# A change to a kernel

A Trainium2 kernel in Tile. Each change is traced through the code before it is run; then its result is given, and at the end why.

## The inputs

From the reference program:

~~~python
D_MODEL = 1024
BATCH = 1
SEQ = 2048
DEPTH = 1
N_GROUPS = 4
GROUP_WIDTH = D_MODEL // N_GROUPS
HEADS_PER_GROUP = 4
HEAD_DIM = GROUP_WIDTH // HEADS_PER_GROUP
DIFF_QK_DIM = HEAD_DIM // 2
D_FF = 4 * D_MODEL
CHUNK = 64
Q_BLOCK = 128
CONV_WIDTH = 4
NORM_EPS = 1e-6
IN_WIDTHS = (GROUP_WIDTH,) * 4 + (GROUP_WIDTH,) * 3 + (GROUP_WIDTH,) * 4 + (HEADS_PER_GROUP,) + (GROUP_WIDTH,) * 4 + (HEADS_PER_GROUP,) * 2
IN_COLS = 15 * GROUP_WIDTH + 3 * HEADS_PER_GROUP
kernel_name = "hybrid_parallel_groups_hgrn2_diff_fox_mlstm"
_drawn_inputs = setup_inputs
def setup_inputs(seed: int = 0) -> dict:
    key = jax.random.key(seed)
    ks = jax.random.split(key, 24)
    D, G, H, L = D_MODEL, GROUP_WIDTH, HEADS_PER_GROUP, DEPTH
    nrm = jax.random.normal
    f32 = jnp.float32
    return {
        "x": nrm(ks[0], (BATCH, SEQ, D), f32),
        "c": nrm(ks[1], (BATCH, D), f32),
        "w_ada": nrm(ks[2], (L, D, 6 * D), f32) * 0.5 * D ** -0.5,
        "b_ada": 0.01 * nrm(ks[3], (L, 6 * D), f32),
        "norm_mix_gain": 1.0 + 0.05 * nrm(ks[4], (L, D), f32),
        "norm_ff_gain": 1.0 + 0.05 * nrm(ks[5], (L, D), f32),
        "w_in": nrm(ks[6], (L, D, IN_COLS), f32) * D ** -0.5,
        "w_out": nrm(ks[7], (L, D, D), f32) * D ** -0.5,
        "hg_lb_logits": 0.5 * nrm(ks[8], (L, G), f32),
        "hg_norm_gain": 1.0 + 0.05 * nrm(ks[9], (L, HEAD_DIM), f32),
        "diff_qn_gain": 1.0 + 0.05 * nrm(ks[10], (L, DIFF_QK_DIM), f32),
        "diff_kn_gain": 1.0 + 0.05 * nrm(ks[11], (L, DIFF_QK_DIM), f32),
        "diff_lambda": 0.1 * nrm(ks[12], (L, 4, DIFF_QK_DIM), f32),
        "diff_sub_gain": 1.0 + 0.05 * nrm(ks[13], (L, HEAD_DIM), f32),
        "fox_qn_gain": 1.0 + 0.05 * nrm(ks[14], (L, HEAD_DIM), f32),
        "fox_kn_gain": 1.0 + 0.05 * nrm(ks[15], (L, HEAD_DIM), f32),
        "fox_f_bias": jnp.linspace(1.0, 4.0, H, dtype=f32)[None, :] + 0.01 * nrm(ks[16], (L, H), f32),
        "mlstm_conv": nrm(ks[17], (L, CONV_WIDTH, 2 * G), f32) * CONV_WIDTH ** -0.5,
        "mlstm_i_bias": 0.01 * nrm(ks[18], (L, H), f32),
        "mlstm_f_bias": jnp.linspace(3.0, 6.0, H, dtype=f32)[None, :] + 0.01 * nrm(ks[19], (L, H), f32),
        "w_ff1": nrm(ks[20], (L, D, D_FF), f32) * D ** -0.5,
        "w_ff2": nrm(ks[21], (L, D_FF, D), f32) * D_FF ** -0.5,
    }
def setup_inputs(seed=0):
    import zlib
    import numpy as np
    out = dict(_drawn_inputs(seed))
    spreads = {}
    factors = {'b_ada': 3.581,
     'norm_mix_gain': 4.061,
     'hg_norm_gain': 8.0,
     'diff_qn_gain': 8.0,
     'diff_kn_gain': 8.0,
     'diff_lambda': 5.894,
     'diff_sub_gain': 36.481,
     'fox_qn_gain': 21.798,
     'fox_kn_gain': 23.573,
     'mlstm_i_bias': 200.0,
     'norm_ff_gain': 8.0,
     'mlstm_conv': 3.647}
    for name, (base, spread) in spreads.items():
        noise = np.random.default_rng([zlib.crc32(name.encode()), seed]).standard_normal(out[name].shape)
        drawn = base * np.exp(spread * noise) if base else spread * noise
        out[name] = __import__('jax').numpy.asarray(drawn.astype(out[name].dtype))
    for name, factor in factors.items():
        out[name] = (out[name] * factor).astype(out[name].dtype)
    return out
~~~

## The kernel

This version passes the check below. Parts that the changes do not touch are left out, as marked.

~~~python
from collections import deque
from contextlib import ExitStack
import concourse.bass as bass
import concourse.tile as tile
from concourse import mybir
from concourse._compat import with_exitstack
from concourse.masks import make_identity
F32 = mybir.dt.float32
F32R = mybir.dt.float32r
BF16 = mybir.dt.bfloat16
U8 = mybir.dt.uint8
AF = mybir.ActivationFunctionType
ALU = mybir.AluOpType
AX = mybir.AxisListType
PSUM = bass.MemoryType.PSUM
DRAM = bass.MemoryType.DRAM
P = 128
S = 2048
D = 1024
# ... lines 20 to 22 left out
HD = 64
DQ = 32
DFF = 4096
CT = 512
NC = S // CT
TB = CT // P
# ... lines 29 to 38 left out
class Slots:
    def __init__(self, tiles, name=""):
        self.tiles = list(tiles)
        self.free_ = deque(range(len(self.tiles)))
        self.name = name
        self.low = len(self.tiles)
    def get(self):
        if not self.free_:
            raise RuntimeError(f"no slot left in {self.name}")
        i = self.free_.popleft()
        self.low = min(self.low, len(self.free_))
        return i
    def put(self, *idx):
        self.free_.extend(idx)
    def __getitem__(self, i):
        return self.tiles[i]
@with_exitstack
def hybrid_block(ctx: ExitStack, tc: tile.TileContext, a: dict, out: bass.AP, dbg: dict):
    nc = tc.nc
    cnt = [0]
    def nm(s):
        cnt[0] += 1
        return f"{s}_{cnt[0]}"
# ... lines 62 to 64 left out
    cp = ctx.enter_context(tc.tile_pool(name="const", bufs=1))
    sm = ctx.enter_context(tc.tile_pool(name="small", bufs=2))
    wp = ctx.enter_context(tc.tile_pool(name="weights", bufs=1))
    dr = ctx.enter_context(tc.tile_pool(name="scratch", bufs=1, space=DRAM))
    pp = ctx.enter_context(tc.tile_pool(name="psum", bufs=1, space=PSUM))
    ap = ctx.enter_context(tc.tile_pool(name="arena", bufs=1))
    NFA, NFB, NLS, NST, KST = dbg.get("mem", (14, 18, 15, 4, 2))
    AR = ap.tile([P, (28 + NLS) * 512], F32R, name="AR")
    LW = NFA * 512 + NFB * 520
    AF_ = ap.tile([P, max(LW + NST * KST * WCOLS, 17408)], F32, name="AF")
    hTh = AR[:, 0:4096].rearrange("p (k t) -> p k t", k=KT)
    hTl = AR[:, 4096:8192].rearrange("p (k t) -> p k t", k=KT)
    def cutup(arena, w0, n, w):
        return Slots([arena[:, w0 + i * w:w0 + (i + 1) * w] for i in range(n)])
# ... lines 79 to 83 left out
    FA = cutup(AF_, 0, NFA, CT)
    FB = cutup(AF_, NFA * 512, NFB, 520)
# ... lines 86 to 88 left out
        w = tw[0]
        tw[0] += n
        assert tw[0] <= LW
        return AF_[:p, w:w + n]
    banks = [pp.tile([P, 512], F32, name=f"bank{i}") for i in range(8)]
    rings = dbg.get("st", (2, 2, 1, 3, 0))
# ... lines 95 to 100 stand in the diff
        s.put(i)
        return s[i]
    def small(shape, tag, bufs=2, dtype=F32):
        return sm.tile(shape, dtype, tag=tag, name=nm(tag), bufs=bufs)
    ident = cp.tile([P, P], F32, name="ident")
    make_identity(nc, ident)
    identb = cp.tile([P, P], BF16, name="identb")
    nc.gpsimd.tensor_copy(identb, ident)
    ones = cp.tile([P, P], F32, name="ones")
# ... lines 110 to 112 left out
    cols = cp.tile([P, 96], F32, name="cols")
# ... lines 114 to 119 left out
    pst = ps("R")
    nc.tensor.transpose(pst[:, :64], rows1, ident[:64, :64])
    nc.vector.tensor_copy(cols[:, 0:64], pst[:, :64])
    cact = cp.tile([P, KT], F32, name="cact")
# ... lines 124 to 126 left out
    nc.vector.reciprocal(ce, ce)
    nc.vector.tensor_mul(cact, cols[:, R_C:R_C + 8], ce)
    whi = Slots([wp.tile([P, KT, WCOLS], F32R, name=f"whi{i}") for i in range(2)])
    wlo = Slots([wp.tile([P, KT, WCOLS], F32R, name=f"wlo{i}") for i in range(2)])
    def ring(s):
        i = s.get()
        s.put(i)
        return s[i]
    def soon(key):
        return tc.high_priority(dbg.get("soon", {}).get(key, 0))
    def split_w(r, h, l, e=None):
        if (e or dbg.get("hi", "act")) == "act":
            nc.scalar.activation(h, r, AF.Copy)
# ... lines 140 to 142 left out
    def load_w(pieces, n, stage=raws):
        h, l = ring(whi), ring(wlo)
        step = stage[0].shape[1] // n
        for k0 in range(0, KT, step):
            ks = slice(k0, k0 + step)
# ... lines 148 to 160 left out
    def ada_first(g):
        po = ps("S")
# ... lines 163 to 183 left out
        pm = ps("R")
# ... lines 185 to 190 left out
    def newton(o, ss, inv_n, n):
        ms = small([P, 32], "nw_ms")[:, :n]
# ... lines 193 to 200 left out
    def prep_load(c):
        xs = []
        for tb in range(TB):
# ... lines 204 to 211 left out
        for tb, pair in enumerate(xs):
# ... lines 213 to 218 left out
        for tb, pair in enumerate(xs):
# ... lines 220 to 224 left out
    x0 = prep_load(0)
# ... lines 226 to 310 left out
    bones = cp.tile([P, P], F32, name="bones")
# ... lines 312 to 319 left out
    maskn = cp.tile([P, P], BF16, name="maskn")
# ... lines 321 to 324 left out
    maskp = cp.tile([P, P], BF16, name="maskp")
    nc.gpsimd.tensor_copy(maskp, tmpm2)
    NR = H * TB
    blk = cp.tile([NR, TB], F32, name="blk")
    nc.vector.tensor_reduce(blk, ident[:NR, :NR].rearrange("p (h b) -> p b h", b=TB), AX.X, ALU.add)
    hsel = cp.tile([NR, H], F32, name="hsel")
    nc.vector.tensor_reduce(hsel, ident[:NR, :NR].rearrange("p (h b) -> p h b", b=TB), AX.X, ALU.add)
    lmask = {}
    lms = [setup_tile(P, 64) for _ in range(2)]
    lm1s = setup_tile(P, 64)
    nc.vector.memset(lm1s, 1.0)
    for m in (1, 2, 4, 8, 16):
        nb = P // (2 * m)
        t1, t2, t3 = (t.rearrange("p (b m) -> p b m", m=m) for t in (lm1s, *lms))
        nc.gpsimd.affine_select(t2, t1, pattern=[[-2 * m, nb], [0, m]], compare_op=ALU.is_ge, fill=0.0, base=0,
                                channel_multiplier=1)
        nc.gpsimd.affine_select(t3, t2, pattern=[[2 * m, nb], [0, m]], compare_op=ALU.is_ge, fill=0.0, base=m - 1,
                                channel_multiplier=-1)
        lm = cp.tile([P, 64], U8, name=f"lmask{m}")
        nc.gpsimd.tensor_copy(lm, lms[1])
        lmask[m] = lm
    def positions():
        for c in range(NC):
            pi_, pr = FA[0][0:1, :].bitcast(mybir.dt.int32), FA[1 + c % 2][0:1, :]
            nc.gpsimd.iota(pi_, pattern=[[1, CT]], base=c * CT, channel_multiplier=0)
            nc.vector.tensor_copy(pr, pi_)
            for u in range(2):
                nc.sync.dma_start(kD_d[c][u][384:388, :].rearrange("(o g) t -> o g t", o=1),
                                  pr.unsqueeze(1).broadcast_to([1, H, CT]))
# ... lines 354 to 356 left out
        for h in range(H):
            nc.vector.memset(slr[:, h * 1024:(h + 1) * 1024], SLOPES[h])
        for c in range(NC):
            for u in range(2):
                nc.sync.dma_start(qB_d[c][u][P:P + 4, :].rearrange("(o g) t -> o (g t)", o=1), negr)
# ... lines 362 to 371 stand in the diff
        nc.vector.memset(fsum, 0.0)
        mprev = small([P, H], "mprev", 3)
        nc.vector.memset(mprev, 0.0)
        mstate = [mprev]
        gz = [None] * NC
        def store_y(k, c, src, scale=None):
            hi, lo = ring(KS), ring(KS)
            if scale is None:
                nc.scalar.activation(hi, src, AF.Copy)
                nc.vector.tensor_sub(lo, src, f32(hi))
            else:
                nc.scalar.activation(hi, src, AF.Copy, scale=scale)
# ... lines 384 to 386 left out
            if "yT" in dbg:
                nc.sync.dma_start(dbg["yT"][k * P:(k + 1) * P, c * CT:(c + 1) * CT], f32(hi))
        def dense_cm(W, j):
            h, l = W
            o = ps("D")
# ... lines 392 to 397 left out
        def dense_tm(W, tb, n, hT=(hTh, hTl)):
            h, l = W
            hTh, hTl = hT
            o = ps("D")
            t = slice(tb * P, (tb + 1) * P)
# ... lines 403 to 417 left out
        def logsig(o, x, n):
            e = small([P, n], f"lsg{n}")
# ... lines 420 to 423 left out
        def tok(i, w):
            return FB[i][:, :TB * w].rearrange("p (b w) -> p b w", w=w)
        def rotate(xs, k, pt):
            o = ps(pt)
            for tb in range(TB):
                nc.tensor.transpose(o[:, tb * P:(tb + 1) * P], FB[xs[tb][k // 4]][:, (k % 4) * P:(k % 4 + 1) * P], ident)
            return o
        def modulate(o, hi, lo, g, sh):
            f = FB.get()
            with soon("b"):
                nc.scalar.activation(FB[f][:, :512], o, AF.Identity, scale=g, bias=sh)
            nc.vector.tensor_copy(hi, FB[f][:, :512])
            nc.gpsimd.tensor_tensor(lo, FB[f][:, :512], f32(hi), ALU.subtract)
# ... lines 437 to 443 stand in the diff
            for pair in xs:
                FB.put(*pair)
            for u in range(2):
                us = slice(u * 4, u * 4 + 4)
                nc.sync.dma_start(hh_d[c][:, us], f32(hTh[:, us]))
                nc.sync.dma_start(hl_d[c][:, us], f32(hTl[:, us]))
        def dense_norm(c0, gw, st):
# ... lines 451 to 453 left out
            st["ss"] = ss = small([P, TB, ng], f"qss{gw}")
            for tb in range(TB):
                o = dense_tm(W, tb, G)
                zz = FB[z[tb // 2]][:, (tb % 2) * G:(tb % 2 + 1) * G]
                with soon("b"):
                    nc.scalar.activation(zz, o[:, :G], AF.Copy)
                sq = FB.get()
                nc.scalar.activation(FB[sq][:, :G], zz, AF.Square)
                nc.vector.tensor_reduce(ss[:, tb, :], FB[sq][:, :G].rearrange("p (g w) -> p g w", w=gw), AX.X, ALU.add)
                FB.put(sq)
                yield
        def normed(st, gw, each):
# ... lines 466 to 468 left out
            r = small([P, TB, ng], f"qrs{gw}")
            newton(r.rearrange("p t g -> p (t g)"), ss.rearrange("p t g -> p (t g)"), 1.0 / gw, TB * ng)
            for u in range(2):
                g = slice(u * hg, (u + 1) * hg)
                zr = FB.get()
                for i in range(2):
                    zz = FB[z[i]][:, :CT].rearrange("p (b g w) -> p b g w", b=2, w=gw)[:, :, g, :]
                    nc.gpsimd.tensor_tensor(FB[zr][:, i * G:(i + 1) * G].rearrange("p (b w g) -> p b g w", b=2, w=gw), zz,
                                            r[:, 2 * i:2 * i + 2, g].unsqueeze(3).broadcast_to([P, 2, hg, gw]), ALU.mult)
                yield
                o = ps("R")
                for tb in range(TB):
                    nc.tensor.transpose(o[:, tb * P:(tb + 1) * P], tok(zr, P)[:, tb], ident)
                each(u, o)
                FB.put(zr)
                yield
            FB.put(*z)
        def split(o, gain):
            hi, lo = ring(KS), ring(KS)
            with soon("b"):
                nc.scalar.activation(hi, o, AF.Copy, scale=gain)
# ... lines 490 to 507 left out
        def load_head(c, srcs):
            res = []
# ... lines 510 to 528 left out
                o = ps("S")
# ... lines 530 to 551 left out
        def inverse(zc):
# ... lines 553 to 560 left out
            res = []
# ... lines 562 to 569 left out
        def pv(pls, J, kv, vi, oT, h):
            po = ps("O")
            nsb = 2 * J + 2
            for m in range(nsb // 2):
                last = m == nsb // 2 - 1
                o = ps("T")
                for u in range(2):
                    sb = 2 * m + u
                    for tb in range(2):
                        if last and u == 1 and tb == 0:
                            continue
                        e, _ = pls[tb][sb // 4]
# ... lines 582 to 609 left out
        def fox_rot(c, dk, st):
            def each(u, o):
                hi, lo = split(o, col(R_FK) if dk else gfq)
                A, B = (kA_d, kB_d) if dk else (qA_d, qB_d)
# ... lines 614 to 627 left out
            o = ps("R")
# ... lines 629 to 650 left out
        def fox_attn(c):
            oT = [FA.get(), FA.get()]
            zc = small([P, H * TB], "att_zc", 3)
            for h in range(H):
# ... lines 655 to 659 left out
                for j2 in range(2):
                    J = 2 * c + j2
                    pls = []
                    for tb in range(2):
                        t = slice((2 * j2 + tb) * P, (2 * j2 + tb + 1) * P)
# ... lines 665 to 667 left out
                        pls.append(scores(mm, 2 * J + tb, zc[:, zi:zi + 1]))
                        yield
                    yield from pv(pls, J, kv, 2, oT, h)
                    for pl in pls:
                        FA.put(*[e for e, _ in pl])
                    yield
                QS.put(*q)
                for row in kv:
                    LS.put(*row)
            for j, rz in enumerate(inverse(zc)):
                sg = FA.get()
                nc.sync.dma_start(FA[sg], sg_d[c][j])
                nc.gpsimd.tensor_tensor(FA[oT[j]], FA[oT[j]], FA[sg], ALU.mult)
                FA.put(sg)
                nc.vector.tensor_tensor(FA[oT[j]], FA[oT[j]], rz, ALU.mult)
                store_y(4 + j, c, FA[oT[j]])
            FA.put(*oT)
        def diff_rot(c, dk, st):
            def each(u, o):
                hi, lo = split(o, col(R_DK) if dk else gdq)
                d = (kD_d if dk else qD_d)[c][u]
                for i, part in enumerate((hi, hi, lo) if dk else (hi, lo, hi)):
                    nc.sync.dma_start(d[i * P:(i + 1) * P], part)
            yield from normed(st, DQ, each)
        def diff_attn(c):
            oT = [FA.get(), FA.get()]
            zc = small([P, H * TB], "att_zc", 3)
            for h in range(H):
# ... lines 696 to 700 left out
                for j2 in range(2):
                    J = 2 * c + j2
                    pls = []
                    for tb in range(2):
                        t = slice((2 * j2 + tb) * P, (2 * j2 + tb + 1) * P)
                        zi = h * TB + 2 * j2 + tb
                        two, z = [], (zc[:, zi:zi + 1], small([P, 1], "att_z1", 4))
                        for m in range(2):
                            mm = [(QS[q[m]][0:97, t], lambda p, m=m: LS[kv[p][m]][0:97])]
                            two.append(scores(mm, 2 * J + tb, z[m]))
                            yield
# ... lines 712 to 721 stand in the diff
                    for pl in pls:
                        FA.put(*[e for e, _ in pl])
                    yield
                QS.put(*q)
                for row in kv:
                    LS.put(*row)
            for j, rz in enumerate(inverse(zc)):
                x = FA[oT[j]]
                nc.vector.tensor_tensor(x, x, rz, ALU.mult)
                sq = FA.get()
                r = FA[sq]
                nc.scalar.activation(r, x, AF.Square)
                o = ps("T")
                nc.tensor.matmul(o, bones, r, start=True, stop=True)
                nc.vector.tensor_scalar(r, o, 1.0 / HD, EPS, ALU.mult, ALU.add)
                nc.scalar.activation(r, r, AF.Ln)
                nc.scalar.activation(r, r, AF.Exp, scale=-0.5)
                nc.vector.scalar_tensor_tensor(x, x, gsub, r, ALU.mult, ALU.mult)
# ... lines 740 to 749 stand in the diff
                for e in range(2):
                    rw = slice(e * HD, (e + 1) * HD)
                    rhs = FB[r][rw, rt]
                    if m:
# ... lines 754 to 759 stand in the diff
        def mlstm_gates(c):
            g = gz[c]
            lx = small([P, TB, 4], "mlx")
            nc.vector.tensor_copy(lx, g[:, :, 8:12])
            lf = small([P, TB * 4], "mlf")
            logsig(lf, lx.rearrange("p t h -> p (t h)"), TB * 4)
            o = ps("R")
            nc.tensor.matmul(o[:, :16], triu, lf, start=True, stop=True)
            bm = small([P, 32], "mbm")
            nc.vector.tensor_copy(bm[:, 0:16], o[:, :16])
            v = small([P, TB, 4], "mv")
            nc.vector.tensor_sub(v, g[:, :, 4:8], bm[:, 0:16].rearrange("p (t h) -> p t h", h=4))
            o = ps("R")
# ... lines 773 to 777 left out
            o = ps("R")
            nc.tensor.transpose(o[:, :16], cmr, ident[:16, :16])
            FB.put(f)
            nc.vector.tensor_copy(bm[:, 16:32], o[:, :16])
            o = ps("R")
            nc.tensor.matmul(o[:, :32], elast, bm, start=True, stop=True)
            lst = small([P, 32], "mlst")
            nc.vector.tensor_copy(lst, o[:, :32])
            gt = small([P, TB, 4], "m_g")
            gl = small([P, TB, 4], "m_gl")
            ex = small([P, 4, TB, 4], "m_ex")
            for tb in range(TB):
                s4 = slice(tb * 4, tb * 4 + 4)
                c4 = slice(16 + tb * 4, 16 + tb * 4 + 4)
# ... lines 792 to 794 left out
                mn = small([P, H], "mprev", 3)
# ... lines 796 to 802 left out
            wx = small([P, 4, TB, 4], "m_wx")
            nc.scalar.activation(wx, ex, AF.Exp)
            return v, gt, wx
        def mlstm_dense(c, j, st):
            W = win2(O_MQ + j * P, O_MK + j * P)
            st["x"] = []
            for blk in range(2):
# ... lines 810 to 814 left out
                with soon("b"):
                    nc.scalar.activation(xe[:, 3:3 + CT], o, AF.Copy)
                nc.vector.tensor_copy(halo[:, r, :], xe[:, CT:CT + 3])
                st["x"].append(xi)
                yield
            W = win2(O_MV + j * P, O_MO + j * P)
            vv, og = st["vo"] = FB.get(), FB.get()
            for tb in range(TB):
                o = dense_tm(W, tb, G)
                d = tok(vv, 130)[:, tb].rearrange("p (h w) -> p h w", w=65)
                with soon("b"):
                    nc.scalar.activation(d[:, :, 0:HD], o[:, :P].rearrange("p (h w) -> p h w", w=HD), AF.Copy)
                    nc.gpsimd.memset(d[:, :, HD:HD + 1], 1.0)
                    nc.vector.tensor_copy(tok(og, P)[:, tb], o[:, P:G])
                yield
        def mlstm(c, j, st):
            if j == 0:
                gates_of[c] = mlstm_gates(c)
            v, gt, wx = gates_of[c]
            hs = slice(2 * j, 2 * j + 2)
            vv, og = st["vo"]
            qk = []
            for blk in range(2):
# ... lines 838 to 843 left out
                for t in range(1, 4):
                    nc.vector.scalar_tensor_tensor(y, xe[:, t:t + CT], col(R_CV + 4 * t + r), y, ALU.mult, ALU.add)
                s = FB[si][:, :CT]
                sigmoid(s, y)
                if blk == 0:
                    nc.vector.scalar_tensor_tensor(y, y, HD ** -0.5, s, ALU.mult, ALU.mult)
                else:
                    nc.gpsimd.tensor_tensor(y, y, s, ALU.mult)
                FB.put(xi, si)
                qk.append(yi)
                yield
            q, kc = qk
            kt = FB.get()
            o = ps("R")
# ... lines 858 to 864 stand in the diff
                dg, dd = FB.get(), FB.get()
                nc.gpsimd.tensor_tensor(FB[dg][:, :512].rearrange("p (b h t) -> p b h t", h=2, t=P),
                                        ident.unsqueeze(1).unsqueeze(1).broadcast_to([P, 2, 2, P]),
                                        gt[:, 2 * t2:2 * t2 + 2, hs].unsqueeze(3).broadcast_to([P, 2, 2, P]), ALU.mult)
                po = ps("R")
                nc.tensor.matmul(po, ones, FB[dg][:, :512], start=True, stop=False)
                nc.tensor.matmul(po, identb, maskp.unsqueeze(1).broadcast_to([P, H, P]), start=False, stop=True)
                for i, tb in enumerate(tbs):
                    for e in range(2):
                        cs = slice((2 * i + e) * P, (2 * i + e + 1) * P)
# ... lines 875 to 920 stand in the diff
            store_y(6 + j, c, o)
            FB.put(q, kc, kt, vv, og, hT)
            yield
        def hgrn_dense(c, j, st):
            W = win2(O_HF + j * P, O_HQ + j * P)
            st["fq"] = []
            for blk in range(2):
                o = dense_cm(W, blk)
                st["fq"].append(FB.get())
                with soon("b"):
                    nc.scalar.activation(FB[st["fq"][blk]][:, :CT], o, AF.Copy)
                yield
            W = win2(O_HI + j * P, O_HG + j * P)
            vv, gg = st["vg"] = FB.get(), FB.get()
            for tb in range(TB):
                o = dense_tm(W, tb, G)
                with soon("b"):
                    nc.scalar.activation(tok(vv, P)[:, tb], o[:, :P], AF.Copy)
                    nc.vector.tensor_copy(tok(gg, P)[:, tb], o[:, P:G])
                yield
        def hgrn(c, j, st):
            f_, qq = st["fq"]
            vv, gg = st["vg"]
            kk, t_, bb = FB.get(), FB.get(), FB.get()
            f, e, t, l = FB[f_][:, :CT], FB[kk][:, :CT], FB[t_][:, :CT], FB[bb][:, :CT]
# ... lines 946 to 952 left out
            nc.vector.tensor_scalar(e, e, nomlb[:, j:j + 1], omlb[:, j:j + 1], ALU.mult, ALU.add)
            for tb in range(TB):
                cs = slice(tb * P, (tb + 1) * P)
                nc.vector.tensor_tensor_scan(l[:, cs], ones, t[:, cs], 0.0, ALU.mult, ALU.add)
            FB.put(t_, f_)
# ... lines 958 to 960 left out
            FB.put(gs)
            yield
            dec = small([P, TB], "h_dec")
            qe, kd, kt = FB.get(), FB.get(), FB.get()
            nc.scalar.activation(FB[qe][:, :CT], FB[bb][:, :CT], AF.Exp)
            nc.vector.tensor_copy(dec, tok(qe, P)[:, :, P - 1])
            nc.gpsimd.tensor_mul(FB[qe][:, :CT], FB[qe][:, :CT], FB[qq][:, :CT])
            nc.gpsimd.tensor_tensor(tok(kd, P), tok(bb, P)[:, :, P - 1:P].broadcast_to([P, TB, P]), tok(bb, P),
                                    ALU.subtract)
            nc.scalar.activation(FB[kd][:, :CT], FB[kd][:, :CT], AF.Exp)
            nc.gpsimd.tensor_mul(FB[kd][:, :CT], FB[kd][:, :CT], FB[kk][:, :CT])
            o = ps("R")
            for tb in range(TB):
                nc.tensor.transpose(o[:, tb * P:(tb + 1) * P], FB[kd][:, tb * P:(tb + 1) * P], ident)
            nc.scalar.activation(FB[kt][:, :CT], o, AF.Copy)
# ... lines 976 to 985 stand in the diff
                    x = FB[i][:, :CT].rearrange(how, w=2, m=m, b=nb)
                    return x[:, 0], x[:, 1]
                x = FB.get()
                xl, xr = halves(x, lay)
                bl_, br_ = halves(bb)
                r = bl_[:, :, :, m - 1:m].broadcast_to([P, TB, nb, m])
                nc.gpsimd.tensor_tensor(xl, r, bl_, ALU.subtract)
                nc.gpsimd.tensor_tensor(xr, br_, r, ALU.subtract)
# ... lines 994 to 1040 stand in the diff
            nc.gpsimd.tensor_tensor(ov, ov, r.unsqueeze(2).broadcast_to([P, TB * 2, HD]), ALU.mult)
            nc.gpsimd.tensor_tensor(FB[oo][:, :CT], FB[oo][:, :CT], FB[gg][:, :CT], ALU.mult)
            o = ps("R")
            for tb in range(TB):
                nc.tensor.transpose(o[:, tb * P:(tb + 1) * P], tok(oo, P)[:, tb], ident)
            store_y(j, c, o, scale=col(R_HG))
            FB.put(kk, bb, qq, vv, gg, qe, kt, oo, *at)
            yield
        gate1 = []
        def gate_rows(s, dst):
            for u in range(2):
                dg = FB.get()
                o = ps("R")
# ... lines 1054 to 1057 left out
                nc.scalar.activation(dst[u], o, AF.Copy)
                FB.put(dg)
        def w_out_dense(c, st, u):
# ... lines 1061 to 1072 left out
            xs = [FB.get() for _ in range(TB)]
            st["x"].append(xs)
            for tb in range(TB):
                t0 = c * CT + tb * P
                nc.sync.dma_start(FB[xs[tb]][:, :512], a["x"][0, t0:t0 + P, u * 512:(u + 1) * 512])
            for n in range(2):
                W = load_w([(0, a["w_out"][0][:, u * 512 + n * G:u * 512 + (n + 1) * G])], G)
                ns = slice(n * G, (n + 1) * G)
                for tb in range(TB):
                    o = dense_tm(W, tb, G, st["h"])
                    f = FB.get()
                    with soon("b"):
                        nc.vector.tensor_tensor(FB[f][:, :G], o[:, :G], FB[gate1[u]][:, ns], ALU.mult)
                    x = FB[xs[tb]][:, ns]
                    nc.gpsimd.tensor_add(x, x, FB[f][:, :G])
                    FB.put(f)
                    if n == 1:
                        nc.sync.dma_start(x1_d[c * TB + tb][:, u * 512:(u + 1) * 512], FB[xs[tb]][:, :512])
                    yield
        def second_norm(c, st):
            xs = list(zip(*st["x"]))
# ... lines 1094 to 1109 left out
        def weave(*gens):
            gens = [[g, n, 0.0] for g, n in gens if g is not None]
# ... lines 1112 to 1123 left out
        def with_ada(gen, n):
            for i, _ in enumerate(gen):
                if 2 <= i < 2 + n:
                    b = next(ada_blocks, None)
                    if b is not None:
                        f = [FB.get() for _ in range(3)]
                        ada(b, FB[f[0]][:, :G], [FB[q][:, :512] for q in f[1:]])
                        FB.put(*f)
                yield
        ada_blocks = iter(range(8, 24))
        left = []
        def strand_b():
            rest = None
            xs = x0
            for c in range(NC):
                yield from weave((prep(c, xs), 4), (rest, 4))
# ... lines 1140 to 1142 left out
                yield from dense_norm(O_FK, HD, fk)
                yield from weave((fox_values(c), 4), (fox_rot(c, True, fk), 4))
                yield from weave((dense_norm(O_FQ, HD, fq), 4), (forget(c), 2))
# ... lines 1146 to 1149 left out
                if c + 1 < NC:
                    xs = prep_load(c + 1)
                yield from dense_norm(O_DQ, DQ, dq)
                if c + 1 < NC:
                    prep_norm(xs)
                rest = then(diff_rot(c, False, dq), lambda c=c: qkv_done[c].__setitem__(1, True))
            w, nrest = 0, 4
            for c in range(NC):
                for u in range(4):
                    us = slice(u * 2, u * 2 + 2)
                    nc.sync.dma_start(f32(hTh[:, us]), hh_d[c][:, us])
                    nc.sync.dma_start(f32(hTl[:, us]), hl_d[c][:, us])
                for dense, tail, j in ((mlstm_dense, mlstm, 0), (mlstm_dense, mlstm, 1), (hgrn_dense, hgrn, 0),
# ... lines 1163 to 1169 stand in the diff
                    st = {}
                    yield from weave((w_out_dense(w, st, 0), 8), (rest, nrest))
                    yield from w_out_dense(w, st, 1)
                    rest, nrest = second_norm(w, st), 9
                    w += 1
            left.append((rest, st["h"][0] is hTh))
# ... lines 1176 to 1186 left out
        cost = {"a": dbg.get("ratio", 1.0), "b": 1.0}
        while live:
            s = min(live, key=lambda q: done[q])
            try:
                if dbg.get("pri") == s:
                    with tc.high_priority(dbg.get("prio")):
# ... lines 1193 to 1203 left out
        lows = {"FA": FA.low, "FB": FB.low, "LS": LS.low, "steps": done}
    if dbg.get("stop") == "mix":
        return lows
    HT = S // 2
    HB = HT // P
    rest, low = left[0]
# ... lines 1210 to 1214 left out
    rr = Slots([AR[:, 16384 + 1024 * i:16384 + 1024 * (i + 1)].rearrange("p (j t) -> p j t", j=2) for i in range(4)])
    rf = Slots([AF_[:, 512 * i:512 * (i + 1)] for i in range(4)])
    gate2 = AF_[:, 2048:3072]
    stage = Slots([AF_[:, 3072 + 1024 * i:4096 + 1024 * i] for i in range(3)])
    X = Slots([AF_[:, 6144 + 1024 * i:7168 + 1024 * i] for i in range(3)])
    acc = AF_[:, 9216:9216 + HB * D].rearrange("p (t n) -> p t n", n=D)
# ... lines 1221 to 1250 left out
        for tb in range(TB):
# ... lines 1252 to 1314 left out
~~~

## The check

Each version is built for the chip and then run in the instruction-level simulator with its race detector on. The run must end, and the outputs must be finite and agree with the reference within bounds. A version can fail by a data race, a semaphore race, a deadlock, NaN or inf, wrong values, a read of memory that it has not written, or a refusal by the build. The simulator fills memory that was never written with NaN and refuses most reads of bytes that still belong to an earlier tile. Tile gives a tile its slot at its first write; tiles of one tag take their slots in the order in which the code first writes them, while other ready work may be reordered; a deadlock over slots is found when the kernel is built. The race detector takes semaphore waits and drains, with what follows from them, as order. Queue order serves between TensorE's matmuls and transposes, except in the row-tile case below; on another engine it does not order a compute instruction's write after an earlier compute instruction's read, whatever the distance. It also counts as data races, when nothing orders them, two engines on one PSUM bank and 32-partition quadrant, reads included; two matmuls from different row tiles of one tiling mode into one bank and quadrant; and two Pool instructions in which different Q7 cores both read or both write the same 16 partitions, the cores being counted from each operand's start partition. A wait on an engine's compute instruction covers its earlier compute instructions. Most reads of SBUF or PSUM bytes last written under another tensor's name are refused, padding included.

## Change 1, to the kernel above

~~~diff
--- before.py
+++ after.py
@@ -95,6 +95,7 @@
     psl = {}
     for tag, n, b in zip("STODR", rings, (sum(rings[:i]) for i in range(5))):
         psl[tag] = Slots(banks[b:b + n]) if n else psl["D"]
+    psl["O"] = Slots([b[:, i * 256:(i + 1) * 256] for b in psl["O"].tiles for i in range(2)])
     def ps(tag):
         s = psl[tag]
         i = s.get()
@@ -362,10 +363,12 @@
                 nc.sync.dma_start(qD_d[c][u][384:388, :].rearrange("(o g) t -> o (g t)", o=1),
                                   slr[:, u * 2048:(u + 1) * 2048])
     if True:
-        Cst = cp.tile([P, 2, 2, 65], F32, name="Cst")
-        nc.vector.memset(Cst, 0.0)
-        Hst = cp.tile([P, 2, 2, HD], F32, name="Hst")
-        nc.vector.memset(Hst, 0.0)
+        cst, hst = [], []
+        for j in range(2):
+            cst.append(small([P, 65], f"cst{j}"))
+            hst.append(small([P, HD], f"hst{j}"))
+            nc.vector.memset(cst[j], 0.0)
+            nc.vector.memset(hst[j], 0.0)
         halo = cp.tile([P, 4, 3], F32, name="halo")
         nc.vector.memset(halo, 0.0)
         fsum = cp.tile([H, 1], F32, name="fsum")
@@ -437,7 +440,7 @@
             FB.put(f)
         def prep(c, xs):
             for k in range(KT):
-                o = rotate(xs, k, "R" if c else "".join(t * n for t, n in zip("RDSTO", rings[4:] + rings[3:4] + rings[:3]))[k])
+                o = rotate(xs, k, "R" if c else "DDDSSTTD"[k])
                 modulate(o, hTh[:, k, :], hTl[:, k, :], A1[:, k:k + 1], mod[:, k:k + 1])
                 if k % 2 == 1:
                     yield
@@ -712,10 +715,9 @@
                         ro = small([P, 1], "att_ro", 4)
                         nc.vector.reciprocal(ro, z[1])
                         nc.vector.tensor_scalar(ro, ro, z[0], nlam, ALU.mult, ALU.mult)
-                        for i, ((e0, w), (e1, _)) in enumerate(zip(*two)):
-                            eng = nc.gpsimd if i in dbg.get("pc", ()) else nc.vector
-                            eng.scalar_tensor_tensor(FA[e0][:, :w], FA[e1][:, :w], ro, FA[e0][:, :w], ALU.mult,
-                                                           ALU.add)
+                        for (e0, w), (e1, _) in zip(*two):
+                            x0, x1 = FA[e0][:, :w], FA[e1][:, :w]
+                            nc.vector.scalar_tensor_tensor(x0, x1, ro, x0, ALU.mult, ALU.add)
                             FA.put(e1)
                         pls.append(two[0])
                     yield from pv(pls, J, kv, 2, oT, h)
@@ -740,10 +742,9 @@
                 FA.put(sq)
                 store_y(2 + j, c, x)
             FA.put(*oT)
-        def pair_scores(l, r, tbs, half=None, m=None):
+        def pair_scores(l, r, tbs, banks, half=None, m=None):
             n = half or P
             w = 64 if m else n
-            banks = [ps("R"), ps("R")]
             for i, tb in enumerate(tbs):
                 t0 = tb * P
                 lt, rt = (slice(t0, t0 + P),) * 2 if half is None else (slice(t0, t0 + half), slice(t0 + half, t0 + P))
@@ -754,6 +755,23 @@
                         rhs = rhs.rearrange("p (b w m) -> p w b m", w=2, m=m)[:, 1]
                     nc.tensor.matmul(banks[e][:n, i * w:(i + 1) * w], FB[l][rw, lt], rhs, start=True, stop=True)
             return [b[:n, :len(tbs) * w].rearrange("p (b t) -> p b t", t=w) for b in banks]
+        def new_state(state, pc, w, dec):
+            sl = FB.get()
+            res = [state[0]]
+            for tb in range(TB):
+                new = FB[sl][:, tb * w:(tb + 1) * w] if tb < TB - 1 else small([P, w], state[1])
+                nc.vector.scalar_tensor_tensor(new, res[tb], dec[:, tb:tb + 1], pc[:, tb * w:(tb + 1) * w], ALU.mult,
+                                               ALU.add)
+                res.append(new)
+            return res, sl
+        def outer(l, r, w):
+            pc = ps("R")
+            for tb in range(TB):
+                for e in range(2):
+                    b = e * HD
+                    nc.tensor.matmul(pc[b:b + HD, tb * w:(tb + 1) * w], FB[l][:, tb * P + b:tb * P + b + HD], r(tb)[:, e],
+                                     start=True, stop=True)
+            return pc
         def win2(c0, c1):
             return load_w([(0, w_in[:, c0:c0 + P]), (P, w_in[:, c1:c1 + P])], G)
         gates_of = {}
@@ -858,7 +876,17 @@
             for tb in range(TB):
                 nc.tensor.transpose(o[:, tb * P:(tb + 1) * P], FB[kc][:, tb * P:(tb + 1) * P], ident)
             nc.scalar.activation(FB[kt][:, :CT], o, AF.Copy)
+            kw = FB[kt][:, :CT].rearrange("p (b h w) -> p b h w", h=2, w=HD)
+            nc.gpsimd.tensor_tensor(kw, kw, wx[:, 2, :, hs].unsqueeze(3).broadcast_to([P, TB, 2, HD]), ALU.mult)
+            dec = small([P, TB], "m_dec")
+            for e in range(2):
+                nc.vector.tensor_copy(dec[e * HD:(e + 1) * HD], wx[e * HD:(e + 1) * HD, 1, :, 2 * j + e])
+            def vd(tb):
+                return tok(vv, 130)[:, tb].rearrange("p (h w) -> p h w", w=65)
+            S, sl = new_state((cst[j], f"cst{j}"), outer(kt, vd, 65), 65, dec)
+            cst[j] = S[TB]
             sigmoid(FB[og][:, :CT], FB[og][:, :CT])
+            yield
             hT = FB.get()
             for t2 in range(2):
                 tbs = (2 * t2, 2 * t2 + 1)
@@ -875,46 +903,35 @@
                         nc.scalar.activation(FB[dd][:, cs], po[:, cs], AF.Exp, scale=-1.0,
                                              bias=v[:, tb, 2 * j + e:2 * j + e + 1])
                 FB.put(dg)
-                pe = pair_scores(kc, q, tbs)
+                pe = pair_scores(kc, q, tbs, [ps("R"), ps("R")])
                 for e in range(2):
                     dv = FB[dd][:, :512].rearrange("p (b h t) -> p h b t", h=2, t=P)[:, e]
                     nc.vector.tensor_tensor(dv, pe[e], dv, ALU.mult)
                 yield
+                b2 = slice(2 * t2, 2 * t2 + 2)
+                pn, pq = (ps("R")[:, :260].rearrange("p (b h w) -> p b h w", h=2, w=65) for _ in range(2))
                 for i, tb in enumerate(tbs):
                     t = slice(tb * P, (tb + 1) * P)
-                    vd = tok(vv, 130)[:, tb]
-                    pn = ps("R")
                     for e in range(2):
-                        nc.tensor.matmul(pn[:, e * 65:(e + 1) * 65], FB[dd][:, (2 * i + e) * P:(2 * i + e + 1) * P],
-                                         vd[:, e * 65:(e + 1) * 65], start=True, stop=True)
-                    nc.tensor.matmul(pn[:, 256:386], FB[q][:, t], Cst[:, j].rearrange("p e w -> p (e w)"), start=True,
-                                     stop=True)
-                    kw_ = FB.get()
-                    kw = FB[kw_][:, 0:P].rearrange("p (h w) -> p h w", w=HD)
-                    nd = FB[kw_][:, P:P + 130].rearrange("p (h w) -> p h w", w=65)
-                    nc.gpsimd.tensor_tensor(kw, FB[kt][:, t].rearrange("p (h w) -> p h w", w=HD),
-                                            wx[:, 2, tb, hs].unsqueeze(2).broadcast_to([P, 2, HD]), ALU.mult)
-                    nc.vector.tensor_tensor(nd, pn[:, 256:386].rearrange("p (h w) -> p h w", w=65),
-                                            wx[:, 0, tb, hs].unsqueeze(2).broadcast_to([P, 2, 65]), ALU.mult)
-                    nc.vector.tensor_add(nd, pn[:, 0:130].rearrange("p (h w) -> p h w", w=65), nd)
-                    dn = small([P, 2], "m_dn")
-                    nc.vector.scalar_tensor_tensor(dn, nd[:, :, 64], -1.0, nd[:, :, 64], ALU.mult, ALU.max)
-                    nc.vector.tensor_max(dn, dn, wx[:, 3, tb, hs])
-                    nc.vector.reciprocal(dn, dn)
-                    hv = tok(hT, P)[:, tb]
-                    nc.gpsimd.tensor_tensor(hv.rearrange("p (h w) -> p h w", w=HD), nd[:, :, 0:HD],
-                                            dn.unsqueeze(2).broadcast_to([P, 2, HD]), ALU.mult)
-                    nc.gpsimd.tensor_tensor(hv, hv, tok(og, P)[:, tb], ALU.mult)
-                    pc = ps("R")
-                    nc.tensor.matmul(pc[:, 0:130], kw.rearrange("p h w -> p (h w)"), vd, start=True, stop=True)
-                    for e in range(2):
-                        b = e * HD
-                        cs = Cst[b:b + HD, j, e, :]
-                        nc.vector.scalar_tensor_tensor(cs, cs, wx[b:b + HD, 1, tb, 2 * j + e:2 * j + e + 1],
-                                                       pc[b:b + HD, e * 65:(e + 1) * 65], ALU.mult, ALU.add)
-                    FB.put(kw_)
-                    yield
-                FB.put(dd)
+                        nc.tensor.matmul(pn[:, i, e], FB[dd][:, (2 * i + e) * P:(2 * i + e + 1) * P], vd(tb)[:, e],
+                                         start=True, stop=True)
+                        rw = slice(e * HD, (e + 1) * HD)
+                        nc.tensor.matmul(pq[:, i, e], FB[q][rw, t], S[tb][rw], start=True, stop=True)
+                nd_ = FB.get()
+                nd = FB[nd_][:, 0:260].rearrange("p (b h w) -> p b h w", h=2, w=65)
+                nc.vector.tensor_tensor(nd, pq, wx[:, 0, b2, hs].unsqueeze(3).broadcast_to([P, 2, 2, 65]), ALU.mult)
+                nc.vector.tensor_add(nd, pn, nd)
+                dn = small([P, 2, 2], "m_dn")
+                nc.vector.scalar_tensor_tensor(dn, nd[:, :, :, 64], -1.0, nd[:, :, :, 64], ALU.mult, ALU.max)
+                nc.vector.tensor_max(dn, dn, wx[:, 3, b2, hs])
+                nc.vector.reciprocal(dn, dn)
+                hv = tok(hT, P)[:, b2]
+                nc.gpsimd.tensor_tensor(hv.rearrange("p b (h w) -> p b h w", w=HD), nd[:, :, :, 0:HD],
+                                        dn.unsqueeze(3).broadcast_to([P, 2, 2, HD]), ALU.mult)
+                nc.gpsimd.tensor_tensor(hv, hv, tok(og, P)[:, b2], ALU.mult)
+                FB.put(nd_, dd)
+                yield
+            FB.put(sl)
             o = ps("R")
             for tb in range(TB):
                 nc.tensor.transpose(o[:, tb * P:(tb + 1) * P], tok(hT, P)[:, tb], ident)
@@ -976,10 +993,10 @@
             FB.put(kd)
             yield
             at = [FB.get(), FB.get()]
-            pe = pair_scores(kk, qq, range(TB))
+            pe = pair_scores(kk, qq, range(TB), [ps("R"), ps("R")])
             for e in range(2):
                 nc.vector.tensor_tensor(tok(at[e], P), pe[e], ident.unsqueeze(1).broadcast_to([P, TB, P]), ALU.mult)
-            for m in (1, 2, 4, 8, 16, 32, 64):
+            def level(m):
                 nb = P // (2 * m)
                 lay = "p (c w b m) -> p w c b m" if m == 32 else "p (c b w m) -> p w c b m"
                 def halves(i, how="p (c b w m) -> p w c b m"):
@@ -994,47 +1011,51 @@
                 nc.scalar.activation(FB[x][:, :CT], FB[x][:, :CT], AF.Exp)
                 nc.vector.tensor_tensor(xl, xl, halves(kk)[0], ALU.mult)
                 nc.vector.tensor_tensor(xr, xr, halves(qq)[1], ALU.mult)
-                pe = pair_scores(x, x, range(TB), 64) if m >= 32 else pair_scores(x, x, range(TB), m=m)
-                for e in range(2):
-                    A = tok(at[e], P)
-                    if m == 64:
-                        nc.scalar.activation(A[0:64, :, 64:128], pe[e], AF.Copy)
-                    elif m == 32:
-                        nc.scalar.activation(A[0:32, :, 32:64], pe[e][0:32, :, 0:32], AF.Copy)
-                        nc.scalar.activation(A[64:96, :, 96:128], pe[e][32:64, :, 32:64], AF.Copy)
-                    else:
-                        with soon("b"):
-                            nc.vector.copy_predicated(A.rearrange("p c (b w m) -> p w c b m", w=2, m=m)[:, 1],
-                                                      lmask[m].rearrange("p (b m) -> p b m", m=m).unsqueeze(1).broadcast_to([P, TB, nb, m]),
-                                                      pe[e].rearrange("p c (b m) -> p c b m", m=m))
-                FB.put(x)
-                yield
+                return x
+            for ms in ((1, 2), (4, 8), (16, 32), (64,)):
+                xs = [level(m) for m in ms]
+                two = [ps("R"), ps("R")]
+                pes = [pair_scores(x, x, range(TB), [b[:, i * 256:(i + 1) * 256] for b in two], *((64, None) if m >= 32 else (None, m)))
+                       for i, (m, x) in enumerate(zip(ms, xs))]
+                for m, pe in zip(ms, pes):
+                    for e in range(2):
+                        A = tok(at[e], P)
+                        if m == 64:
+                            nc.scalar.activation(A[0:64, :, 64:128], pe[e], AF.Copy)
+                        elif m == 32:
+                            nc.scalar.activation(A[0:32, :, 32:64], pe[e][0:32, :, 0:32], AF.Copy)
+                            nc.scalar.activation(A[64:96, :, 96:128], pe[e][32:64, :, 32:64], AF.Copy)
+                        else:
+                            nb = P // (2 * m)
+                            with soon("b"):
+                                nc.vector.copy_predicated(
+                                    A.rearrange("p c (b w m) -> p w c b m", w=2, m=m)[:, 1],
+                                    lmask[m].rearrange("p (b m) -> p b m", m=m).unsqueeze(1).broadcast_to([P, TB, nb, m]),
+                                    pe[e].rearrange("p c (b m) -> p c b m", m=m))
+                FB.put(*xs)
+                yield
+            def vt(tb):
+                return tok(vv, P)[:, tb].rearrange("p (h w) -> p h w", w=HD)
+            S, sl = new_state((hst[j], f"hst{j}"), outer(kt, vt, HD), HD, dec)
+            hst[j] = S[TB]
+            yield
             oo = FB.get()
             ss = small([P, TB, 2], "h_ss")
-            held = psl["D"].get()
-            o = psl["D"][held]
+            o = ps("R")
             for tb in range(TB):
                 t = slice(tb * P, (tb + 1) * P)
-                vt = tok(vv, P)[:, tb]
-                nc.tensor.matmul(o[:, t], FB[qe][:, t], Hst[:, j].rearrange("p e w -> p (e w)"), start=True, stop=False)
                 for e in range(2):
-                    nc.tensor.matmul(o[:, tb * P + e * HD:tb * P + (e + 1) * HD], FB[at[e]][:, t],
-                                     vt[:, e * HD:(e + 1) * HD], start=False, stop=(e == 1))
-                pc = ps("R")
-                nc.tensor.matmul(pc[:, 0:P], FB[kt][:, t], vt, start=True, stop=True)
-                for e in range(2):
-                    b = e * HD
-                    hs = Hst[b:b + HD, j, e, :]
-                    nc.vector.scalar_tensor_tensor(hs, hs, dec[b:b + HD, tb:tb + 1], pc[b:b + HD, b:b + HD], ALU.mult,
-                                                   ALU.add)
-                yield
+                    oe = o[:, tb * P + e * HD:tb * P + (e + 1) * HD]
+                    rw = slice(e * HD, (e + 1) * HD)
+                    nc.tensor.matmul(oe, FB[qe][rw, t], S[tb][rw], start=True, stop=False)
+                    nc.tensor.matmul(oe, FB[at[e]][:, t], vt(tb)[:, e], start=False, stop=True)
+            FB.put(sl)
             sq = FB.get()
             nc.scalar.activation(FB[sq][:, :CT], o, AF.Square)
             nc.vector.tensor_reduce(ss.rearrange("p t h -> p (t h)"), FB[sq][:, :CT].rearrange("p (g w) -> p g w", w=HD),
                                     AX.X, ALU.add)
             FB.put(sq)
             nc.scalar.activation(FB[oo][:, :CT], o, AF.Copy)
-            psl["D"].put(held)
             r = small([P, TB * 2], "h_rs")
             newton(r, ss.rearrange("p t h -> p (t h)"), 1.0 / HD, TB * 2)
             ov = FB[oo][:, :CT].rearrange("p (g w) -> p g w", w=HD)
@@ -1163,7 +1184,7 @@
                                        (hgrn_dense, hgrn, 1)):
                     st = {}
                     yield from weave((dense(c, j, st), 6), (rest, nrest))
-                    rest, nrest = with_ada(tail(c, j, st), 2), 11 if tail is mlstm else 15
+                    rest, nrest = with_ada(tail(c, j, st), 2), 8 if tail is mlstm else 8
                 while w < attn_done[0] and w < c or c == NC - 1 and w < NC:
                     while attn_done[0] <= w:
                         yield "wait"
~~~

### Trace

1. Inventory of the hunks, in order.
 - `psl["O"]`: one bank becomes two 256-column slots.
 - `Cst`/`Hst` become per-j tiles, tags `cst0/1`, `hst0/1`, bufs 2.
 - `prep`: bank string for c=0.
 - `diff_attn`: the engine choice is dropped and `x0, x1` are locals.
 - `pair_scores`: takes its banks as an argument.
 - `new_state`, `outer`: new helpers, one R bank and one FB slot `sl`.
 - `mlstm`: kt is scaled in place, `m_dec`, state chain, `pn`/`pq` for two blocks at once.
 - `hgrn`: levels paired, two 256-column halves of each bank; state chain; output `o` from R, `held` removed.
 - `nrest`: 8 and 8.

2. Does halving O let one group disturb another? `rings` is (2,2,1,3,0), so O is one bank, and R is `psl["D"]`, three banks. A `start=True` in one half clears the bits of the whole bank. `pv` runs inside a single attention generator, one after another, so the earlier group has ended in PE order. Both halves belong to one bank tile, so cross-engine accesses are serialized by Tile. The lines of `pv` that use `po` are left out, its width among them.

3. `prep` string: the old expression with rings gives D×3, S×2, T×2, O, which is "DDDSSTTO". The new one is "DDDSSTTD": the O entry, now only 256 wide, is gone. `rotate` writes 512 columns, so this removal is needed, and it is made.

4. Does `x0` in `diff_attn` damage `x0 = prep_load(0)`? It is assigned inside `diff_attn`, so it is local there; `strand_b` still reads the outer one. `S` in `mlstm` and `hgrn` hides the constant 2048, and no printed line of either function uses that constant.

5. State tiles. `cst[0]` is memset in slot a. Chunk 0 writes `sl` columns 0:65, 65:130, 130:195 and a new `small` in slot b. Chunk 1 wants slot a, whose last readers are chunk 0's tb=0 scan step and `pq` matmuls, all earlier in the code. There is no slot cycle. `new_state` reads one PSUM input, `pc`, and `res[tb]` from SBUF, both [P,65], which is legal. `dec` is written for partitions 0:64 and 64:128 by the two copies before use.

6. `outer`: K=128, output partitions 0:64 or 64:128, so these are column tiles with a common row range. Columns end at 4·65=260 and the bank holds 512. Each product is a single matmul with `start=True`, so cleared bits do no harm. The old head-diagonal blocks are what it computes.

7. FB budget, 18 slots. `hgrn` at the paired levels: kk, bb, qq, vv, gg, qe, kt, at×2, xs×2 = 11. At the end: nine, oo and sl = 11, then sq after `FB.put(sl)` = 11. The old peak was also 11. With a next dense (4), 15; with `w_out_dense` (4, plus two if gate1 comes from FB), 17. `with_ada` takes 3 after yields 2 and 3, when `hgrn` holds 9: with a next dense, 9+4+3 = 16. `mlstm` peaks at 9 (vv, og, q, kc, kt, sl, hT, dg, dd). The budget holds on the printed lines.

8. Ring reuse. In `mlstm`, `po`, two of `pe`, then `pn`, `pq`: every bank is consumed before the next yield or third get. In `hgrn`, `o` is read twice before any further `ps`, with no yield between; dropping `held` is therefore sound.

9. `pair_scores` at paired levels: `two[e]` receives only row range e, columns 0:256 for the first m and 256:512 for the second. The rows e=0 and e=1 stay in different banks. For (16,32), DVE reads one half and ScalarE the other half of a bank; Tile serializes them.

10. `hgrn` output: `FB[qe][rw, t], S[tb][rw]` has K=64, rows 0:64 for e=0 and 64:128 for e=1, both into `o`, all four quadrants. Between them stands `FB[at[e]][:, t]`, K=128, into the same bank. Each region is started and completed before the next start, so accumulation is right. The shared bank ties the sequence row 0, full, row 64, full, so two different row tiles of the 64-row mode are never neighbours.

11. `mlstm` output has another shape: `pq[:, i, e]` takes `FB[q][rw, t], S[tb][rw]`, K=64. For i=0, e=0 it is row tile 0, columns 0:65 of the `pq` bank; for e=1 it is row tile 64, columns 65:130 of the same bank and the same quadrants. The full-array matmul between them in the code, `pn[:, i, e]`, goes into a different bank. Does anything keep it between?

12. Dependencies: `pn[:, 0, 1]` needs the `dv` product of e=1. `pq[:, 0, 1]` needs q, S[0] and the free bank. If no dense get falls at the yield, the three-bank ring gives po=k, pe=k+1,k+2, pn=k, pq=k+1; bank k+1 is free after the e=0 product. So `pq` of e=1 can be ready while `pn` of e=1 still waits for DVE. Ready work may be reordered, and then pq(0,0) and pq(0,1) are issued side by side. The Trainium skill's PSUM page says different row tiles may not access one bank at the same time and that software must synchronise them; it measured `PSUM_COLLISION` or wrong sums. Tile gives two TensorE writes queue order only, and queue order does not serve across row tiles. No semaphore stands between the two.

13. The old lines avoided it: `FB[q][:, t]` with the zero-padded `Cst[:, j]` was K=128. The removed zero blocks were what kept this on one row range. The remaining arithmetic, `nd`, `dn` [P,2,2] and `hv`, has matching shapes, and every tile is written before it is read.

14. Weighing: spaces, shapes, values and slots close. What stays open is the `pq` bank written from row tiles 0 and 64, kept apart only by `pn` matmuls into another bank, which scheduling need not leave in place. If they do stay there, the order may be enough and the version would pass. The forecast is a PSUM data race between the `pq` matmuls.

Verdict before the run: it fails with a data race (chance of passing: 42 in 100).

### Result

The version failed with a data race.

~~~text
PsumBankConflict: PSUM bank conflict (core 0): PE WRITE(bank7_82) and the earlier PE WRITE(bank7_82) both use PSUM bank 7, partitions 0-31, and nothing orders them: the earlier instruction is PE instruction #4291 and engine PE is only synchronized with PE instructions through #4261. PSUM collision: two Tensor Engine matmuls from different row tiles (stationary operands at SBUF partitions 0 and 64, tiling mode 64x128) write the same PSUM bank quadrant (partitions 0-127 and 0-127) without ordering. The PE array runs different row tiles of one tiling mode concurrently; on trn2 this is NRT error 1004 (PSUM_COLLISION) at 4 or more fp32 columns per matmul and silently wrong sums at 1-2 columns.
Prior Instruction I-7635 :  PE Matmult out=[dt.float32@bank7_82_set:[[512, 128], [1, 65]]] in=[dt.float32@cst0_10_555_set:[[65, 64], [1, 65]], dt.float32@AF_74_set+12888:[[18672, 64], [1, 128]]] start_tensor_calc=True stop_tensor_calc=True tile_size=(64, 128) tile_position=(0, 0) 
Current Instruction I-7637 :  PE Matmult out=[dt.float32@bank7_82_set+65:[[512, 128], [1, 65]]] in=[dt.float32@cst0_10_555_set+4160:[[65, 64], [1, 65]], dt.float32@AF_74_set+1207896:[[18672, 64], [1, 128]]] start_tensor_calc=True stop_tensor_calc=True tile_size=(64, 128) tile_position=(64, 0)  update:S[PE_49]+=4
~~~

## Trying a fix

Steps 11 and 12 found it: I-7635 and I-7637 are `pq(0,0)` and `pq(0,1)`, rows 0 and 64 in bank 7. Each row range needs its own bank; `o` in `hgrn`, separated only by full-array matmuls, gets the same cure.

~~~diff
--- before.py
+++ after.py
@@ -910,5 +910,6 @@
                 yield
                 b2 = slice(2 * t2, 2 * t2 + 2)
-                pn, pq = (ps("R")[:, :260].rearrange("p (b h w) -> p b h w", h=2, w=65) for _ in range(2))
+                pn = ps("R")[:, :260].rearrange("p (b h w) -> p b h w", h=2, w=65)
+                pq = [ps("R")[:, :130].rearrange("p (b w) -> p b w", w=65) for _ in range(2)]
                 for i, tb in enumerate(tbs):
                     t = slice(tb * P, (tb + 1) * P)
@@ -917,8 +918,10 @@
                                          start=True, stop=True)
                         rw = slice(e * HD, (e + 1) * HD)
-                        nc.tensor.matmul(pq[:, i, e], FB[q][rw, t], S[tb][rw], start=True, stop=True)
+                        nc.tensor.matmul(pq[e][:, i], FB[q][rw, t], S[tb][rw], start=True, stop=True)
                 nd_ = FB.get()
                 nd = FB[nd_][:, 0:260].rearrange("p (b h w) -> p b h w", h=2, w=65)
-                nc.vector.tensor_tensor(nd, pq, wx[:, 0, b2, hs].unsqueeze(3).broadcast_to([P, 2, 2, 65]), ALU.mult)
+                for e in range(2):
+                    nc.vector.tensor_tensor(nd[:, :, e], pq[e],
+                                            wx[:, 0, b2, 2 * j + e].unsqueeze(2).broadcast_to([P, 2, 65]), ALU.mult)
                 nc.vector.tensor_add(nd, pn, nd)
                 dn = small([P, 2, 2], "m_dn")
@@ -1042,9 +1045,9 @@
             oo = FB.get()
             ss = small([P, TB, 2], "h_ss")
-            o = ps("R")
+            o = [ps("R")[:, :TB * HD].rearrange("p (b w) -> p b w", w=HD) for _ in range(2)]
             for tb in range(TB):
                 t = slice(tb * P, (tb + 1) * P)
                 for e in range(2):
-                    oe = o[:, tb * P + e * HD:tb * P + (e + 1) * HD]
+                    oe = o[e][:, tb]
                     rw = slice(e * HD, (e + 1) * HD)
                     nc.tensor.matmul(oe, FB[qe][rw, t], S[tb][rw], start=True, stop=False)
@@ -1052,9 +1055,11 @@
             FB.put(sl)
             sq = FB.get()
-            nc.scalar.activation(FB[sq][:, :CT], o, AF.Square)
+            for e in range(2):
+                nc.scalar.activation(tok(sq, P)[:, :, e * HD:(e + 1) * HD], o[e], AF.Square)
             nc.vector.tensor_reduce(ss.rearrange("p t h -> p (t h)"), FB[sq][:, :CT].rearrange("p (g w) -> p g w", w=HD),
                                     AX.X, ALU.add)
             FB.put(sq)
-            nc.scalar.activation(FB[oo][:, :CT], o, AF.Copy)
+            for e in range(2):
+                nc.scalar.activation(tok(oo, P)[:, :, e * HD:(e + 1) * HD], o[e], AF.Copy)
             r = small([P, TB * 2], "h_rs")
             newton(r, ss.rearrange("p t h -> p (t h)"), 1.0 / HD, TB * 2)
~~~

Each output bank now receives one 64-row range, and its next user waits for the read that follows. `pn` and both `pq` fill the three-bank ring without a yield before their reads; `hgrn` takes two banks of 256 columns. FB counts are unchanged, and `nd`, `sq` and `oo` keep their layouts. A fault hidden behind the first one, perhaps in the O halves or in left-out lines, remains the main risk; passing is likely. Chance of passing: 83 in 100.

The patched version passed the check.

The run confirms that the patched version passes in the simulator; it was not run on a chip. The patch cures the fault: row ranges 0 and 64 of `pq` now write different banks, and the batched state products stay. It gives up the ring's third bank during the output step and the single evacuation of `pq`, `Square` and `Copy`. The `hgrn` hunk was not tested alone, so its need is not proven. A bank for each row range is one cure and not the only one: a semaphore wait between the two writes would also order them.

## Why change 1 failed

The rule that decides the case is the check's own, with the Trainium skill's PSUM page behind it: queue order serves between TensorE instructions except across row tiles of one tiling mode that write one bank and quadrant.

What protected these lines before the change was the product over all 128 rows, `FB[q][:, t]` with the zero-padded `Cst[:, j]`: it had one row tile.

A chip may be exposed too: the page measured error 1004 at 4 or more columns when such writes meet. Whether this pair overlaps with a `pn` matmul between is not run.

The trace in hindsight. Steps 11 to 13 decided it, and they hold. The result settles step 14's open doubt for this version: the race detector reports the pair. It does not show whether `pn` stayed between them, since the second instruction's PE number is not printed, so the reordering in step 12 remains a guess. Step 10's closing of the `hgrn` output, on an intervening full-array matmul into the same bank, is untested: the patched version splits those banks as well. Step 2 rested on left-out lines of `pv`, step 7 partly on whether gate1 comes from FB; the patched version leaves both as they were and passes.

To carry over. When a matmul is cut into products on different row tiles, as the zero-padded 128-row one is here on partitions 0-63 and 64-127, check that the row tiles of one tiling mode write different PSUM banks or different quadrants, or that a semaphore wait or a drain, and not queue order alone, separates them.
